# A change to a kernel

A Trainium2 kernel in raw Bass. Each change is traced through the code before it is run; then its result is given, and at the end why.

## The inputs

From the reference program:

~~~python
D_MODEL = 1024
BATCH = 1
SEQ = 2048
DEPTH = 2
CHUNK = 64
N_A_LAYERS = DEPTH // 2
N_B_LAYERS = DEPTH - N_A_LAYERS
RET_HEADS = D_MODEL // 256
RET_QK_DIM = D_MODEL // RET_HEADS
RET_V_DIM = 2 * D_MODEL // RET_HEADS
RET_WIDTH = RET_HEADS * RET_V_DIM
RET_IN = 2 * D_MODEL + 2 * RET_WIDTH
ROPE_BASE = 10000.0
SWA_HEADS = 16
SWA_KV_HEADS = 4
SWA_GROUP = SWA_HEADS // SWA_KV_HEADS
SWA_HEAD_DIM = D_MODEL // SWA_HEADS
SWA_WIDTH = SWA_HEADS * SWA_HEAD_DIM
SWA_IN = 2 * SWA_WIDTH
KV_WIDTH = 2 * SWA_KV_HEADS * SWA_HEAD_DIM
WINDOW = 128
WINDOW_CHUNKS = WINDOW // CHUNK
BAND = WINDOW_CHUNKS * CHUNK
REL_BUCKETS = 32
REL_MAX_DIST = 128
DN_ALPHA = (2 * DEPTH) ** 0.25
DN_BETA = (8 * DEPTH) ** -0.25
LN_EPS = 1e-5
GN_EPS = 1e-5
NEG_INF = -1e30
kernel_name = "yoco_retention_swa_sink_hybrid"
_drawn_inputs = setup_inputs
def setup_inputs(seed: int = 0) -> dict:
    key = jax.random.key(seed)
    ks = jax.random.split(key, 10)
    x = jax.random.normal(ks[0], (BATCH, SEQ, D_MODEL), jnp.float32)
    ret_w_in = jax.random.normal(ks[1], (N_A_LAYERS, D_MODEL, RET_IN), jnp.float32) * D_MODEL ** -0.5
    ret_w_out = jax.random.normal(ks[2], (N_A_LAYERS, RET_WIDTH, D_MODEL), jnp.float32) * (RET_WIDTH ** -0.5 * DN_BETA)
    swa_w_in = jax.random.normal(ks[3], (N_B_LAYERS, D_MODEL, SWA_IN), jnp.float32) * D_MODEL ** -0.5
    swa_w_out = jax.random.normal(ks[4], (N_B_LAYERS, SWA_WIDTH, D_MODEL), jnp.float32) * (SWA_WIDTH ** -0.5 * DN_BETA)
    swa_w_kv = jax.random.normal(ks[5], (D_MODEL, KV_WIDTH), jnp.float32) * D_MODEL ** -0.5
    swa_sinks = jax.random.normal(ks[6], (N_B_LAYERS, SWA_HEADS), jnp.float32) * 0.5
    rel_bias_table = jax.random.normal(ks[7], (REL_BUCKETS, SWA_HEADS), jnp.float32) * 0.5
    ln_gain = 1.0 + 0.02 * jax.random.normal(ks[8], (DEPTH, D_MODEL), jnp.float32)
    ln_bias = 0.02 * jax.random.normal(ks[9], (DEPTH, D_MODEL), jnp.float32)
    return {"x": x, "ret_w_in": ret_w_in, "ret_w_out": ret_w_out, "swa_w_in": swa_w_in,
            "swa_w_out": swa_w_out, "swa_w_kv": swa_w_kv, "swa_sinks": swa_sinks,
            "rel_bias_table": rel_bias_table, "ln_gain": ln_gain, "ln_bias": ln_bias}
def setup_inputs(seed=0):
    import zlib
    import numpy as np
    out = dict(_drawn_inputs(seed))
    spreads = {}
    factors = {'swa_sinks': 35.358, 'rel_bias_table': 4.176}
    for name, (base, spread) in spreads.items():
        noise = np.random.default_rng([zlib.crc32(name.encode()), seed]).standard_normal(out[name].shape)
        drawn = base * np.exp(spread * noise) if base else spread * noise
        out[name] = __import__('jax').numpy.asarray(drawn.astype(out[name].dtype))
    for name, factor in factors.items():
        out[name] = (out[name] * factor).astype(out[name].dtype)
    return out
~~~

## The kernel

This version passes the check below. Parts that the changes do not touch are left out, as marked.

~~~python
from contextlib import ExitStack
import numpy as np
import concourse.bass as bass
from concourse import mybir
ALU = mybir.AluOpType
ACT = mybir.ActivationFunctionType
AX = mybir.AxisListType
F32 = mybir.dt.float32
F32R = mybir.dt.float32r
P = 128
D = 1024
SEQ = 2048
SB = 512
HT = SB // 2
NS = SEQ // SB
NT = SB // P
KD = D // P
RH, RQ, RV = 4, 256, 512
RW = RH * RV
CHUNK = 64
NCH = SB // CHUNK
HEADS, KVH, HD = 16, 4, 64
KVC = KVH * HD
# ... lines 24 to 41 left out
PAIRS = []
# ... lines 43 to 53 left out
VG = 4
RO, KV = 72, 100
Q0, Q1, G0, G1, SO = 104, 108, 112, 116, 120
# ... lines 57 to 72 left out
def prior(s, p, m):
    c = m // 2
    n = FILLS[c].index(p)
    in_turn = PAIRS[FILLS[c][n - 1]][0] != "kv"
    return 2 * (s * len(FILLS[c]) + n) - int(in_turn and m % 2 == 0)
# ... lines 78 to 83 left out
AHEAD, LOAD_AHEAD = 3, 4
# ... lines 85 to 91 left out
def ahead(g, n=AHEAD):
    return REAL[RING[g] + n] if g in RING and RING[g] + n < len(REAL) else NS * NP
def before(g, n):
    return REAL[RING[g] - n] if RING[g] >= n else -1
def plain(s, p):
    return s < PLAIN_BLOCKS and p in PLAIN
def plain_head(H):
    return H % RH == 0 and H // RH < PLAIN_BLOCKS
# ... lines 100 to 103 left out
LOADED, SPLITS = [], []
for _g in range(NS * NP):
    LOADED.append(0 if vacant(_g) else (LOADED[before(_g, LS)] if RING[_g] >= LS else 0) + 16 * loads(_g))
    SPLITS.append((SPLITS[-1] if SPLITS else 0) + (not vacant(_g)))
def n_state(n):
# ... lines 109 to 127 stand in the diff
NU = len(UNITS)
STEPS = NU + 3
# ... lines 130 to 150 left out
def build(nc, a):
    with ExitStack() as ctx:
        base = [(nc.sbuf_base + 31) // 32 * 32]
        def at(name, shape, off, dt=F32):
            return nc.alloc_sbuf_tensor_at(name, shape, dt, offset=off)
        def reserve(nbytes):
            off = base[0]
# ... lines 158 to 162 left out
        KB = 1024
        X = reserve(64 * KB)
# ... lines 165 to 171 left out
        vt = at("vt", [P, NT, KVC], X + 29 * KB)
# ... lines 173 to 175 left out
        R = reserve(32 * KB)
# ... lines 177 to 195 left out
        W = reserve(LS * 4 * KB)
        stage = at("stage", [P, LS, 2, 512], W)
        w_lo = at("w_lo", [P, LS, 2, 512], W, F32R)
        Z = reserve(16 * KB)
        v_raw = at("v_raw", [P, NT, RV], Z)
        v_lo = at("v_lo", [P, NT, RV], Z, F32R)
        v_hi = at("v_hi", [P, NT, RV], Z + 8 * KB, F32R)
        r_out = at("r_out", [P, NT, RV], Z + 8 * KB)
        z = at("z", [P, NT, D], Z)
# ... lines 205 to 211 stand in the diff
        onehot = at("onehot", [BUCKETS, NREL], G + 1 * KB)
        brow = sb("brow", [HEADS, NREL])
        state = sb("state", [P, 2, 2, RV])
        QT, KT = reserve(4 * KB), reserve(4 * KB)
        qrT = at("qrT", [P, 2, SB], QT)
        krT = at("krT", [P, 2, SB], KT)
        sum_hi = [at(f"sum_hi{i}", [P, 4, HT], off, F32R) for i, off in enumerate((QT, KT))]
        KK = reserve(4 * KB)
# ... lines 220 to 245 left out
        accs = ctx.enter_context(nc.psum_tensor("accs", [P, 4, 512], F32))
        acc = [accs[:, m, :] for m in range(4)]
        bank = [None] * 4 + [ctx.enter_context(nc.psum_tensor(f"bank{i}", [P, 512], F32)) for i in range(4, 8)]
        def signal(name):
            return ctx.enter_context(nc.semaphore(name))
        w_loaded = [signal(f"w_loaded{i}") for i in range(LS)]
        w_hi_made, w_split, products = signal("w_hi_made"), signal("w_split"), signal("products")
        x_free, y_free = signal("x_free"), signal("y_free")
        acc_free = [x_free, x_free, y_free, y_free]
        rope_loaded = signal("rope_loaded")
        x_loaded = [signal(f"x_loaded{w}") for w in range(4)]
        res_loaded = [signal(f"res_loaded{t}") for t in range(NT)]
        gb_loaded, kv_moved = signal("gb_loaded"), signal("kv_moved")
        stored = [signal(f"stored{i}") for i in range(2)]
# ... lines 260 to 267 stand in the diff
        sums_stored = [signal(f"sums_stored{i}") for i in range(2)]
        t_made = signal("t_made")
# ... lines 270 to 274 left out
        x1_turned, x1_hi_made, x1_split = signal("x1_turned"), signal("x1_hi_made"), signal("x1_split")
# ... lines 276 to 284 left out
        ln_dve, ln_pool = signal("ln_dve"), signal("ln_pool")
# ... lines 286 to 295 left out
        bias_made, bias_copied, bias_spread = signal("bias_made"), signal("bias_copied"), signal("bias_spread")
# ... lines 297 to 308 left out
        REP = CHUNK * NREL
# ... lines 310 to 313 left out
        def wait_stored(eng, n):
            eng.wait_ge(t_stored[T_BUF[n]], 16 * T_NTH[n])
# ... lines 316 to 337 left out
        def bias_band(j, kvh):
            off = (4 * kvh + 2 * j) * REP + CHUNK - 1
# ... lines 340 to 342 left out
        def x_part(s, u, i):
# ... lines 344 to 386 left out
        def _(sp):
# ... lines 388 to 408 left out
            def store(s, t):
                sp.wait_ge(ln_dve, 8 * s + NT + t + 1)
# ... lines 411 to 440 left out
            for s in range(NS):
                for p in range(NP):
                    load_pair(ahead(s * NP + p, LOAD_AHEAD))
                    to_load = s + 1 if p >= SO else s
                    if 0 < to_load < NS and p in SUM_LOADS:
                        n = SUM_LOADS[p]
                        sp.wait_ge(products, used(to_load * NP - 1 if p < SO else s * NP + (SO + 9 if n == 0 else SO + 7)))
# ... lines 448 to 475 left out
                    if p in (RO + 10, RO + 12):
                        t = 2 + (p - RO - 10) // 2
                        sp.wait_ge(turned, 16 * (s + 1))
                        sp.dma_start(z[:, t, :], x_rows[s * SB + t * P:s * SB + (t + 1) * P, :])\
                            .then_inc(res_loaded[t], 16)
                    if p in (RO + 14, RO + 19):
                        i = (p - RO - 14) // 5
                        sp.wait_ge(gated, 16 * (s + 1))
                        sp.dma_start(gb[:, i, :], a[("ln_gain", "ln_bias")[i]][0].partition_broadcast(P))\
                            .then_inc(gb_loaded, 16)
                    if p == KV:
                        if s == 0:
                            sp.wait_ge(bias_spread, 16)
# ... lines 489 to 491 left out
                                             bias_band(i, kvh)).then_inc(bias_loaded, 16)
# ... lines 493 to 498 stand in the diff
                        for m in range(4):
                            sp.wait_ge(acc_free[m], emptied(s, KV, m))
                        sp.wait_ge(carried, s + 1)
                        lo, hi = slice(0, CHUNK), slice(CHUNK, P)
                        for src, dst, par in ((lo, hi, 0), (hi, lo, 1)):
                            sp.dma_start(kT[dst, par:KVH:2, CHUNK:], kT[src, par:KVH:2, CHUNK:]).then_inc(kv_moved, 16)
                        sp.dma_start(vs[hi, :, :], vt[lo, :, :]).then_inc(kv_moved, 16)
                        sp.dma_start(vs[lo, 1:NT, :], vt[hi, 0:NT - 1, :]).then_inc(kv_moved, 16)
# ... lines 507 to 516 left out
        def _(pe):
            def mm3(dst, lhs, rhs, start, stop, reopened=False):
                mm = nc.tensor.matmul
                mm(dst, lhs[0], rhs[0], start=start, stop=False, skip_group_check=reopened)
                mm(dst, lhs[0], rhs[1], start=False, stop=False, skip_group_check=reopened)
                return mm(dst, lhs[1], rhs[0], start=False, stop=stop, skip_group_check=reopened)
            def weights(g, u, cols=slice(0, 512)):
                return w_hi[:, RING[g] % HS, u, cols], w_lo[:, RING[g] % LS, u, cols]
            def wait_weights(g):
                pe.wait_ge(w_split, SPLITS[g])
            def x1_tile(k, cols):
                return x1_hi[:, k, cols], x1_lo[:, k, cols]
            def plain_pair(s, p, u):
                kind, c, _, i = PAIRS[p]
# ... lines 531 to 625 left out
            def turn_x1(s, t):
# ... lines 627 to 629 left out
                pe.wait_ge(ln_dve, 8 * s + t + 1)
                for g in range(2):
                    u = 2 * t + g
                    if u >= 4:
                        pe.wait_ge(x1_split, 8 * s + u - 3)
                    turn(bank[4 + u % 4], z[:, t, g * 512:(g + 1) * 512], x1_turned)
# ... lines 636 to 663 stand in the diff
                    values(2, k)
                for k in range(KD):
                    if k % 4 == 0:
                        pe.wait_ge(x1_split, 8 * s + 6 + k // 4 + 1)
                    mm = values(3, k)
                mm.then_inc(products, 1)
                for k in range(KD):
                    done = [keys(0, 1, k), keys(1, 1, k)]
                    if k == KD - 1:
# ... lines 673 to 691 left out
            def retain(H, t):
# ... lines 693 to 695 left out
                if t == 0:
                    if plain_head(H):
                        pe.wait_ge(x_free, emptied(H // RH, VG, 1))
# ... lines 699 to 702 left out
                if t == 2:
                    s, h = divmod(H, RH)
                    if plain_head(H):
                        pe.wait_ge(y_free, emptied(s, VG + 2, 3))
# ... lines 707 to 712 left out
                values = (v_hi[:, t, :], v_lo[:, t, :])
# ... lines 714 to 725 left out
            def attend(s, k):
                if k < NU:
                    g, c = UNITS[k]
                    if k == 0:
                        pe.wait_ge(kv_moved, 80 * (s + 1))
                        pe.wait_ge(x1_split, 8 * (s + 1))
                    if c == 0:
                        for m in range(4):
                            pe.wait_ge(acc_free[m], emptied(s, Q1 if g else Q0, m))
# ... lines 735 to 811 left out
        def _(act):
            copy = nc.scalar.activation
            def make_hi(g):
                if g >= NS * NP or vacant(g):
                    return
                act.wait_ge(w_loaded[RING[g] % LS], LOADED[g])
                need(act, products, used(before(g, HS)))
                copy(w_hi[:, RING[g] % HS], stage[:, RING[g] % LS], ACT.Copy).then_inc(w_hi_made, 1)
# ... lines 820 to 823 left out
            def split_x(s, w):
                act.wait_ge(x_loaded[w], 16 * (s + 1))
                if s > 0:
                    act.wait_ge(products, used((s - 1) * NP + SO + (3 if w < 2 else 5)))
                copy(x_pair(w, 0), x_rows_of(s, w), ACT.Copy).then_inc(x_hi, 1)
# ... lines 829 to 838 left out
            def split_ro(s, n):
                q, b = RO_PARTS[n]
                if q == "P1":
                    act.wait_ge(r_copied, 16 * s + 8)
                    act.wait_ge(products, used(s * NP + 3 * HEAD + VG + 1))
                elif q == "P2":
                    act.wait_ge(r_copied, 16 * s + (14 if b else 12))
                    act.wait_ge(products, used(s * NP + 3 * HEAD + VG + 5))
                elif q == "P6":
                    act.wait_ge(r_summed, 8 * s + (S2B if b else S1A))
                    act.wait_ge(products, used(s * NP + 3 * HEAD + VG + 9))
                elif q == "P5":
                    act.wait_ge(r_summed, 8 * s + (S1B if b else S1A))
                    act.wait_ge(products, used(s * NP + 3 * HEAD + VG + 13))
                elif q == "P7":
                    act.wait_ge(r_summed, 8 * s + S3B)
                    act.wait_ge(products, used(s * NP + RO + 3))
                elif q == "P3":
                    act.wait_ge(r_summed, 8 * s + (S4B if b else S4A))
                    act.wait_ge(products, used(s * NP + RO + 7))
                else:
                    act.wait_ge(r_copied, 16 * (s + 1))
                    act.wait_ge(products, used(s * NP + RO + 11))
                copy(ro_dest(n, 0), ro_source(n), ACT.Copy).then_inc(ro_hi, 1)
            def split_so(s, n):
                q = SO_PARTS[n][0]
                hi, _, src = so_view(n)
# ... lines 866 to 868 left out
                elif q == "P2":
                    act.wait_ge(og_dve, 3 * s + n)
                    act.wait_ge(products, used(s * NP + SO - 1))
                elif q in ("P6", "P5", "P7", "P3"):
                    act.wait_ge(o_summed, 4 * s + {"P6": 2, "P5": 3, "P7": 1, "P3": 4}[q])
                    act.wait_ge(products, used(s * NP + SO - 1))
# ... lines 875 to 907 left out
            def square_z(s, t):
                act.wait_ge(z_shifted, NT * s + t + 1)
# ... lines 910 to 916 left out
            def turn_x1_hi(s, t):
                for g in range(2):
                    u = 2 * t + g
                    act.wait_ge(x1_turned, 8 * s + u + 1)
                    if t == 0:
                        act.wait_ge(products, used(s * NP + RO + 23))
                    copy(x1_hi[:, 4 * g:4 * g + 4, t * P:(t + 1) * P],
                         bank[4 + u % 4][:].rearrange("p (e n) -> p e n", e=4), ACT.Copy).then_inc(x1_hi_made, 1)
            for w in range(4):
                split_x(0, w)
                if w < AHEAD:
                    make_hi(w)
            for s in range(NS):
                for p in range(NP):
# ... lines 931 to 937 stand in the diff
                        split_x(s, 2)
                        split_x(s, 3)
# ... lines 940 to 944 left out
                    if h < RH and j < VG:
# ... lines 946 to 956 left out
                        if j == 3:
# ... lines 958 to 961 left out
                            copy(qrT[:], accs[:, 0:2, :], ACT.Copy).then_inc(x_free, 2)
                    if h < RH and j >= VG:
# ... lines 964 to 967 left out
                        if v == 1 and not plain_head(H):
# ... lines 969 to 971 left out
                            act.wait_ge(products, full(s, p, 1))
                            copy(v_raw[:, 0:2, :], accs[:, 0:2, :], ACT.Copy).then_inc(x_free, 2)
# ... lines 974 to 981 stand in the diff
                            if s == 0:
                                act.wait_ge(xs_split, 4)
                            else:
                                act.wait_ge(stored[0], 32 * s)
                                act.wait_ge(stored[1], 32 * s)
                                act.wait_ge(ln_dve, 8 * s)
                            need(act, dstate_full, 8 * H)
                            need(act, turned, 4 * H)
                            act.wait_ge(products, used(s * NP + VG + 2) + 1)
                            copy(v_hi[:, 0:2, :], accs[:, 0:2, :], ACT.Copy).then_inc(v_hi_made, 1)
                            act.wait_ge(products, used(s * NP + VG + 3))
                            copy(v_hi[:, 2:4, :], accs[:, 2:4, :], ACT.Copy).then_inc(v_hi_made, 1)
# ... lines 994 to 1000 left out
                        if plain_head(H):
                            if j - 1 in retain_slots(H)[:2]:
                                t = retain_slots(H).index(j - 1)
                                state_to_hi(H, t + 1)
# ... lines 1005 to 1010 stand in the diff
                                act.wait_ge(products, used(s * NP + VG + 7))
                                copy(sg[:, 2:4, :], accs[:, 2:4, :], ACT.Silu).then_inc(y_free, 4)
                        if not plain_head(H) and v == 5:
                            need(act, gated, 4 * H)
                            if h == 0:
                                need(act, ln_dve, 8 * s)
                            state_to_hi(H, 0)
                            if h == 0:
                                make_hi(ahead(g))
                            act.wait_ge(products, full(s, p, 1))
                            copy(sg[:, 0:2, :], accs[:, 0:2, :], ACT.Copy).then_inc(x_free, 2)
# ... lines 1022 to 1024 left out
                        if not plain_head(H) and v == 9:
                            for i in range(2):
                                empty(s, p, i, sg[:, 2 + i, :]).then_inc(acc_free[i], 1)
# ... lines 1028 to 1032 left out
                        if not plain_head(H) and v == 11:
# ... lines 1034 to 1036 left out
                            copy(v_hi[:, 2:4, :], accs[:, 0:2, :], ACT.Copy).then_inc(v_hi_made, 1)
# ... lines 1038 to 1061 left out
                    if p == KV + 2:
                        act.wait_ge(products, full(s, KV + 3, 0))
                        for e in range(2):
                            rows = slice(e * HD, (e + 1) * HD)
                            cp = copy(kT[rows, e, CHUNK:], acc[0][rows, :], ACT.Copy)
                        cp.then_inc(acc_free[0], 1)
                        make_hi(ahead(g))
                        make_hi(ahead(g, AHEAD + 1))
                    if s + 1 < NS and p in NEXT_SUMS[:2]:
                        next_sum_hi(s, NEXT_SUMS.index(p))
# ... lines 1072 to 1078 stand in the diff
                                .then_inc(acc_free[m], 1)
                    if p == Q0 + 3:
                        make_hi(ahead(g))
                    for k in range(STEPS):
# ... lines 1083 to 1096 left out
                        if k == first_step(p):
                            make_hi(ahead(g))
                        if k < NU:
                            act.wait_ge(lowest_ready, NU * s + k + 1)
                            need(act, p_inv, NU * s + k)
                            for i in range(4):
                                scores = pr[:, k % 3, i, 0:BAND + 1]
                                exped = copy(scores, scores, ACT.Exp, bias=lowest[:, i:i + 1], scale=-1.0,
# ... lines 1105 to 1111 stand in the diff
                    if s + 1 < NS and p in NEXT_SUMS[2:]:
                        next_sum_hi(s, NEXT_SUMS.index(p))
                    if p == G1 + 3:
                        for m in range(4):
# ... lines 1116 to 1123 stand in the diff
        @block.vector
        def _(dve):
# ... lines 1126 to 1133 left out
            def make_lo(g):
                if g >= NS * NP or vacant(g):
                    return
                dve.wait_ge(w_hi_made, SPLITS[g])
                nc.vector.tensor_tensor(w_lo[:, RING[g] % LS], stage[:, RING[g] % LS], w_hi[:, RING[g] % HS].bitcast(F32),
                                        sub).then_inc(w_split, 1)
            def split_x(s, w):
                dve.wait_ge(x_hi, 4 * s + w + 1)
                nc.vector.tensor_tensor(x_pair(w, 1), x_rows_of(s, w), x_pair(w, 0).bitcast(F32),
                                        sub).then_inc(x_split, 1)
# ... lines 1144 to 1148 left out
            def first_x_sums():
                tt = nc.vector.tensor_tensor
                tt(s3_tmp[:], x_part(0, 0, 0), x_part(0, 0, 1), sub).then_inc(x_summed, 1)
                dve.wait_ge(x_summed, 1)
                tt(s2_tmp[:], x_part(0, 1, 1), s3_tmp[:], sub).then_inc(x_summed, 1)
                dve.wait_ge(x_summed, 2)
                tt(x_part(0, 0, 0), s2_tmp[:], x_part(0, 0, 0), add).then_inc(x_summed, 1)
                tt(x_part(0, 1, 0), x_part(0, 1, 0), s2_tmp[:], sub).then_inc(x_summed, 1)
# ... lines 1157 to 1175 left out
            def begin_t(n):
                b = t_buf[T_BUF[n]]
                dve.wait_ge(t_loaded[T_BUF[n]], 32 * T_NTH[n])
# ... lines 1179 to 1195 left out
            def rope_k_products(H):
# ... lines 1197 to 1204 left out
                nc.vector.tensor_tensor(krT[:], accs[:, 2:4, :], both(2), ALU.mult).then_inc(y_free, 2)
# ... lines 1206 to 1220 left out
            def ro_sum(s, name):
# ... lines 1222 to 1231 left out
                elif name == "S2A":
                    dve.wait_ge(products, used(s * NP + 3 * HEAD + VG + 9))
# ... lines 1234 to 1239 left out
                elif name == "S1A":
                    dve.wait_ge(products, used(s * NP + 3 * HEAD + VG + 13))
# ... lines 1242 to 1304 left out
            def onto_z(s, p, q, t, c, n=2):
# ... lines 1306 to 1308 left out
                nc.vector.scalar_tensor_tensor(out=zs, in0=zs, scalar=ALPHA, in1=ps, op0=ALU.mult, op1=add,
                                               accum_out=total).then_inc(acc_free[bank_of(q, 0)], n)
            def more_z_sum(s, p, q, before, t, c):
                m = bank_of(before, t % 2)
                dve.wait_ge(products, full(s, p, t % 2))
                dve.wait_ge(acc_free[m], emptied(s, first_pair("so", 0, before), m))
                zs, ps = z_and_acc(q, t, c, 1)
                nc.vector.scalar_tensor_tensor(out=zs, in0=zs, scalar=1.0, in1=ps, op0=ALU.mult, op1=add,
                                               accum_out=zsum[:, t, c:c + 1]).then_inc(acc_free[bank_of(q, 0)], 1)
            def centre(s, t):
                for q in ("P2", "P3") if t < 2 else ("P7", "P4"):
                    m = bank_of(q, t % 2)
                    dve.wait_ge(acc_free[m], emptied(s, first_pair("so", 0, q), m))
# ... lines 1322 to 1324 left out
            def more_z(s, p, q, before, t, c, n=2):
                m = bank_of(before, t % 2 + n - 1)
                dve.wait_ge(products, full(s, p, t % 2 + n - 1))
                dve.wait_ge(acc_free[m], emptied(s, first_pair(PAIRS[p][0], 0, before), m))
                zs, ps = z_and_acc(q, t, c, n)
                nc.vector.tensor_tensor(zs, zs, ps, add).then_inc(acc_free[bank_of(q, 0)], n)
            def half_stats(s, kind, q, t, c):
                m = bank_of(q, t % 2)
                dve.wait_ge(acc_free[m], emptied(s, first_pair(kind, 0, q), m))
# ... lines 1334 to 1389 left out
            def ln_scale(t):
                nc.vector.scalar_tensor_tensor(out=z[:, t, 0:512], in0=z[:, t, 0:512], scalar=rstd[:, t:t + 1],
                                               in1=gb[:, 1, 0:512], op0=ALU.mult, op1=add).then_inc(ln_dve, 1)
# ... lines 1393 to 1395 left out
            def ln_bias(s, w, t):
                dve.wait_ge(dve_chain, chain[0])
                dve.wait_ge(rstd_ready, 24 * s + 16 + NT * w + t + 1)
                nc.vector.scalar_tensor_tensor(out=z[:, t, :], in0=z[:, t, :], scalar=rstd[:, t:t + 1],
                                               in1=gb[:, 1, :], op0=ALU.mult, op1=add).then_inc(ln_dve, 1)
            def add_epsilon(s, t):
                dve.wait_ge(z_squared, NT * s + t + 1)
# ... lines 1403 to 1445 left out
            def turn_x1_lo(s, t):
                for g in range(2):
                    u = 2 * t + g
                    ix = (slice(None), slice(4 * g, 4 * g + 4), slice(t * P, (t + 1) * P))
                    dve.wait_ge(x1_hi_made, 8 * s + u + 1)
                    nc.vector.tensor_tensor(x1_lo[ix], bank[4 + u % 4][:].rearrange("p (e n) -> p e n", e=4),
                                            x1_hi[ix].bitcast(F32), sub).then_inc(x1_split, 1)
# ... lines 1453 to 1481 left out
            nc.vector.tensor_scalar(brow[:], bank[7][0:HEADS, 0:NREL], -1.0, None, ALU.mult).then_inc(bias_copied, 1)
# ... lines 1483 to 1485 left out
            for s in range(NS):
                for p in range(NP):
# ... lines 1488 to 1490 left out
                    last_tail = SO + 11 if s == NS - 1 else NP
                    if h < RH and j == VG:
                        rope_k_products(H)
                    score_first = h < RH and j == score_slot(H) + 1
                    if score_first:
# ... lines 1496 to 1502 stand in the diff
                        split_x(s, 3)
                    if p < NT and s > 0:
                        ln_step(s - 1, p)
                    if h < RH and j < VG:
# ... lines 1507 to 1513 left out
                    if h < RH and j >= VG:
# ... lines 1515 to 1519 left out
                        if v == 2:
                            rope_q_sums()
                            if h == 0:
                                make_lo(ahead(g))
                        if not plain_head(H) and v == 3:
                            dve.wait_ge(products, full(s, p, 1))
# ... lines 1526 to 1531 stand in the diff
                            dve.wait_ge(v_hi_made, 2 * H + 1)
                        if plain_head(H) and v == 4:
                            nc.vector.tensor_tensor(v_lo[:, 0:2, :], accs[:, 0:2, :], v_hi[:, 0:2, :].bitcast(F32),
                                                    sub).then_inc(x_free, 2)
                            dve.wait_ge(v_hi_made, 2 * H + 2)
                            nc.vector.tensor_tensor(v_lo[:, 2:4, :], accs[:, 2:4, :], v_hi[:, 2:4, :].bitcast(F32),
                                                    sub).then_inc(y_free, 2)
                            make_lo(ahead(g))
                        elif v == 4:
# ... lines 1541 to 1544 left out
                        if v == 5 and h == 0 and not plain_head(H):
                            make_lo(ahead(g))
                        if plain_head(H) and j - 1 in retain_slots(H)[:2]:
                            after_retain(H, retain_slots(H).index(j - 1))
                        if not plain_head(H) and v == 8:
                            after_retain(H, 0)
                        if not plain_head(H) and v == 10:
                            dve.wait_ge(x_free, emptied(s, first_pair("vg", h, "P7"), 1))
                            nc.vector.tensor_tensor(sg[:, 2:4, :], sg[:, 2:4, :], accs[:, 2:4, :], add)\
# ... lines 1554 to 1559 stand in the diff
                        if not plain_head(H) and v == 13:
                            dve.wait_ge(products, full(s, p, 1))
                            dve.wait_ge(x_free, emptied(s, first_pair("vg", h, "P6"), 1))
                            nc.vector.tensor_tensor(sg[:, 0:2, :], sg[:, 0:2, :], accs[:, 2:4, :], add)\
                                .then_inc(y_free, 2)
                    if p == RO:
                        after_retain(H - 1, 2)
                    if p == RO + 3:
# ... lines 1568 to 1583 left out
                    if p == KV:
                        turn_x1_lo(s, 1)
                        output_sums(s, "ro", KV - 1)
# ... lines 1587 to 1589 left out
                        if s + 1 < NS:
                            sum_parts(s)
# ... lines 1592 to 1598 stand in the diff
                        for e in range(2):
                            rows = slice(e * HD, (e + 1) * HD)
                            cp = nc.vector.tensor_copy(kT[rows, 2 + e, CHUNK:], acc[1][rows, :])
                        cp.then_inc(acc_free[1], 1)
                        make_lo(ahead(g))
                        make_lo(ahead(g, AHEAD + 1))
                    if s + 1 < NS and p in NEXT_SUMS[:2]:
                        next_sum_lo(s, NEXT_SUMS.index(p))
# ... lines 1607 to 1613 stand in the diff
                            nc.vector.tensor_scalar(qT[:, :, 4 * c + m, :],
                                                    acc[m].rearrange("p (c q) -> p c q", q=CHUNK),
                                                    -HD ** -0.5, None, ALU.mult).then_inc(acc_free[m], 1)
                    if p == Q0 + 3:
                        make_lo(ahead(g))
                    if p == Q1 + 3:
                        dve.wait_ge(kv_moved, 80 * (s + 1))
                        nc.vector.tensor_copy(kcar[:], kT[:, :, SB:SB + CHUNK])
                        nc.vector.tensor_copy(vcar[CHUNK:P, :], vt[CHUNK:P, NT - 1, :]).then_inc(carry_saved, 1)
# ... lines 1623 to 1632 left out
                    if p == G1 + 3:
                        dve.wait_ge(o_copied, NU * (s + 1))
                        for n, (c0, j0, j1) in enumerate(((0, 4, 6), (0, 6, 8), (4, 4, 8))):
                            m = (1, 3, 3)[n]
                            dve.wait_ge(acc_free[m], emptied(s, G1, m))
                            og = qT[:, c0:c0 + 4, j0:j1, :]
                            nc.vector.tensor_tensor(og, og, sgT[:, c0:c0 + 4, j0:j1, :], ALU.mult).then_inc(og_dve, 1)
# ... lines 1640 to 1646 stand in the diff
                        s2v = s2_tmp[:].rearrange("p j (c q) -> p j c q", q=CHUNK)
                        s3v = s3_tmp[:].rearrange("p j (c q) -> p j c q", q=CHUNK)
                        if p == SO:
# ... lines 1650 to 1652 left out
                        elif p == SO + 2:
# ... lines 1654 to 1659 left out
                        nc.vector.tensor_tensor(out_, x, y, op).then_inc(o_summed, 1)
                    if p == last_tail:
# ... lines 1662 to 1669 stand in the diff
                        if (in_block, end) == (s, p):
                            end_t(n)
        @block.gpsimd
        def _(pool):
# ... lines 1674 to 1680 left out
            def load_t(n, in_block, at_slot):
                b = T_BUF[n]
                if 0 < at_slot < RO:
# ... lines 1684 to 1690 stand in the diff
                    pool.dma_start(t_buf[b][:, u], raw_set(n)[:, u]).then_inc(t_loaded[b], 16)
            def store_t(n):
                pool.wait_ge(t_made, T_RANK[n])
                pool.dma_start(t_prep[n], t_buf[T_BUF[n]][:].rearrange("p u j n -> p (u j) n"))\
                    .then_inc(t_stored[T_BUF[n]], 16)
            def load_part(s, n):
# ... lines 1697 to 1701 left out
                pool.wait_ge(products, used((s - 1) * NP + RO + 14 + 3 * n))
# ... lines 1703 to 1705 left out
            def inverse_root(n, i):
# ... lines 1707 to 1712 left out
                else:
                    pool.wait_ge(ln_dve, 8 * s + i + 1)
# ... lines 1715 to 1749 left out
            for s in range(NS):
                for p in range(NP):
# ... lines 1752 to 1755 left out
                    if p == 30 and s == 0:
                        pool.wait_ge(bias_copied, 1)
# ... lines 1758 to 1789 left out
                    if p in (G1, G1 + 1):
                        cs_ = slice(0, 4) if p == G1 else slice(4, 8)
                        pool.wait_ge(o_copied, NU * s + NCH)
                        for m in range(4):
                            pool.wait_ge(acc_free[m], emptied(s, G0, m))
# ... lines 1795 to 1846 left out
~~~

## The check

Each version is built for the chip and then run in the instruction-level simulator with its race detector on. The run must end, and the outputs must be finite and agree with the reference within bounds. A version can fail by a data race, a semaphore race, a deadlock, NaN or inf, wrong values, a read of memory that it has not written, or a refusal by the build. The simulator fills memory that was never written with NaN and refuses most reads of bytes that still belong to an earlier tile.

## Change 1, to the kernel above

~~~diff
--- before.py
+++ after.py
@@ -109,19 +109,23 @@
     return n + 1 - min(n // 4 + 1, RH)
 T_SETS = 28
 RO_SET, SO_SET = 16, 24
-T_PLAN = [(4, 0, 0, -1, 4, 4), (5, 1, 0, -1, 5, 5), (6, 2, 0, 1, 6, 6), (7, 3, 0, 2, 7, 7), (8, 0, 0, 6, 9, 10),
-          (9, 1, 0, 7, 11, 11), (10, 2, 0, 8, 18, 18), (11, 3, 0, 9, 19, 19), (12, 0, 0, 12, 19, 19), (13, 1, 0, 13, 20, 20),
-          (14, 2, 0, 20, 29, 31), (15, 1, 0, 22, 31, 34), (16, 3, 0, 21, 36, 36), (17, 2, 0, 33, 37, 37),
-          (18, 3, 0, 38, 47, 49), (19, 2, 0, 39, 49, 52), (20, 3, 0, 51, 54, 54), (21, 2, 0, 54, 56, 56),
-          (22, 3, 0, 56, 65, 65), (23, 3, 0, 67, 72, 72),
-          (24, 0, 0, 88, 100, 100), (25, 1, 0, 88, 104, 104), (26, 2, 0, 100, 106, 106), (27, 3, 0, 100, 109, 109),
-          (0, 0, 1, 88, 100, 100), (1, 1, 1, 88, 104, 104), (2, 2, 1, 100, 106, 106), (3, 3, 1, 100, 109, 109)]
+T_PLAN = [(4, 4, 0, -1, 4, 4), (5, 0, 0, -1, 5, 5), (6, 1, 0, -1, 6, 6), (7, 2, 0, 1, 8, 8), (8, 3, 0, 2, 10, 10),
+          (9, 1, 0, 8, 11, 11), (10, 0, 0, 7, 18, 18), (11, 2, 0, 11, 19, 19), (12, 3, 0, 12, 20, 20), (13, 1, 0, 18, 21, 21),
+          (14, 2, 0, 22, 31, 31), (15, 1, 0, 25, 34, 34), (16, 3, 0, 23, 36, 36), (17, 2, 0, 35, 38, 38),
+          (18, 2, 0, 41, 47, 49), (19, 3, 0, 39, 52, 52), (20, 2, 0, 53, 55, 55), (21, 3, 0, 55, 57, 57),
+          (22, 3, 0, 61, 66, 66), (23, 3, 0, 70, 73, 73),
+          (24, 0, 0, 88, 100, 100), (25, 2, 0, 100, 104, 104), (26, 3, 0, 100, 106, 106), (27, 4, 0, 103, 109, 109),
+          (0, 0, 1, 88, 100, 100), (1, 2, 1, 100, 104, 104), (2, 3, 1, 100, 106, 106), (3, 4, 1, 103, 109, 109)]
 T_BUF = {n: b for n, b, _, _, _, _ in T_PLAN}
 T_RANK = {n: i + 1 for i, (n, _, _, _, _, _) in enumerate(T_PLAN)}
 T_NTH = {n: [x[1] for x in T_PLAN[:T_RANK[n]]].count(b) for n, b, _, _, _, _ in T_PLAN}
-LATE_SETS = [[n for n, _, in_block, load, _, _ in T_PLAN if in_block == s and load >= 88] for s in range(NS)]
+T_LAST_EARLY = [n for n, buf, _, load, _, _ in T_PLAN if buf == 4 and load < RO][-1]
+def late_sets(s, *bufs):
+    return [n for n, buf, in_block, load, _, _ in T_PLAN if in_block == s and load >= 88 and buf in bufs]
 def score_slot(H):
     return VG + 2 if plain_head(H) else VG + 5
+def late_lo(H):
+    return () if plain_head(H) else (VG + 3, VG + 11)
 def retain_slots(H):
     return (VG + 4, VG + 5, VG + 6) if plain_head(H) else (VG + 7, VG + 10, VG + 13)
 UNITS = [(0, c) for c in range(NCH)] + [(1, c) for c in range(NCH)]
@@ -205,7 +209,7 @@
         xbuf_first = at("xbuf_first", [P, KD, SB], Z)
         G = reserve(8 * KB)
         t_buf = [at(f"t_buf{i}", [P, 2, 2, 512], off)
-                 for i, off in enumerate((R, R + 8 * KB, R + 16 * KB, R + 24 * KB))]
+                 for i, off in enumerate((R, R + 8 * KB, R + 16 * KB, R + 24 * KB, G))]
         sg = at("sg", [P, NT, RV], G)
         gb = at("gb", [P, 2, D], G)
         table = at("table", [BUCKETS, HEADS], G)
@@ -260,8 +264,8 @@
         bias_loaded = signal("bias_loaded")
         state_stored = [signal(f"state_stored{i}") for i in range(2)]
         state_loaded = [signal(f"state_loaded{i}") for i in range(2)]
-        t_loaded = [signal(f"t_loaded{i}") for i in range(4)]
-        t_stored = [signal(f"t_stored{i}") for i in range(4)]
+        t_loaded = [signal(f"t_loaded{i}") for i in range(5)]
+        t_stored = [signal(f"t_stored{i}") for i in range(5)]
         sums_loaded = [signal(f"sums_loaded{i}") for i in range(4)]
         parts_loaded, parts_summed = signal("parts_loaded"), signal("parts_summed")
         sums_hi, sums_split = signal("sums_hi"), signal("sums_split")
@@ -493,6 +497,8 @@
                     if p in (G1, G1 + 2):
                         i = (p - G1) // 2
                         sp.wait_ge(ln_dve, 8 * s + NT)
+                        for n in late_sets(s, 4):
+                            wait_stored(sp, n)
                         sp.dma_start(gb[:, i, :], a[("ln_gain", "ln_bias")[i]][1].partition_broadcast(P))\
                             .then_inc(gb_loaded, 16)
                     if p == KV + 6:
@@ -636,28 +642,45 @@
             def kv_block(s):
                 g0 = s * NP + KV
                 def values(t, k):
-                    return mm3(acc[2 + t // 2][:, (t % 2) * KVC:(t % 2 + 1) * KVC], x1_tile(k, slice(t * P, (t + 1) * P)),
+                    return mm3(acc[2 + t % 2][:, (t // 2) * KVC:(t // 2 + 1) * KVC], x1_tile(k, slice(t * P, (t + 1) * P)),
                                weights(g0 + k // 2, k % 2, slice(KVC, 512)), k == 0, k == KD - 1)
+                def value_part(t, k, x_part, w_part, start, stop):
+                    x = x1_tile(k, slice(t * P, (t + 1) * P))[x_part]
+                    w = weights(g0 + k // 2, k % 2, slice(KVC, 512))[w_part]
+                    nc.tensor.matmul(acc[2 + t][:, 0:KVC], x, w, start=start, stop=stop)
                 def keys(m, i, k):
                     w = weights(g0 + k // 2, k % 2, slice(m * P, (m + 1) * P))
                     return mm3(acc[m][:, i * HT:(i + 1) * HT], w, x1_tile(k, slice(i * HT, (i + 1) * HT)),
                                k == 0, k == KD - 1)
                 turn_x1(s, 1)
-                pe.wait_ge(acc_free[2], prior(s, KV, 2))
+                for m in (2, 3):
+                    pe.wait_ge(acc_free[m], prior(s, KV, m))
+                for t in range(2):
+                    for k in range(KD):
+                        if t == 0 and k % 2 == 0:
+                            pe.wait_ge(w_hi_made, SPLITS[g0 + k // 2])
+                        if k % 4 == 0:
+                            pe.wait_ge(x1_hi_made, 8 * s + 2 * t + k // 4 + 1)
+                        value_part(t, k, 0, 0, k == 0, False)
+                for k in range(KD):
+                    if k % 4 == 0:
+                        pe.wait_ge(x1_split, 8 * s + k // 4 + 1)
+                    value_part(0, k, 1, 0, False, False)
                 for t in range(2):
                     for k in range(KD):
                         if t == 0 and k % 2 == 0:
                             wait_weights(g0 + k // 2)
-                        if k % 4 == 0:
-                            pe.wait_ge(x1_split, 8 * s + 2 * t + k // 4 + 1)
-                        values(t, k)
+                        value_part(t, k, 0, 1, False, t == 0 and k == KD - 1)
+                for k in range(KD):
+                    if k % 4 == 0:
+                        pe.wait_ge(x1_split, 8 * s + 2 + k // 4 + 1)
+                    value_part(1, k, 1, 0, False, k == KD - 1)
                 for m in range(2):
                     pe.wait_ge(acc_free[m], prior(s, KV, m))
                     for k in range(KD):
                         keys(m, 0, k)
                 turn_x1(s, 2)
                 turn_x1(s, 3)
-                pe.wait_ge(acc_free[3], prior(s, KV, 3))
                 for k in range(KD):
                     if k % 4 == 0:
                         pe.wait_ge(x1_split, 8 * s + 4 + k // 4 + 1)
@@ -931,7 +954,7 @@
                     g = s * NP + p
                     h, j = divmod(p, HEAD)
                     H = RH * s + h
-                    hi_behind = h < RH - 1 and j == VG + 9 or p in (VG + 3, VG + 4 if plain(s, p) else VG + 5, RO + 8, KV - 1, KV + 2, KV + 3, Q0 + 3)
+                    hi_behind = h < RH and (j == VG + 3 or h < RH - 1 and j == VG + 9) or p in (SO + 10, SO + 12, VG + 4 if plain(s, p) else VG + 5, RO + 8, KV - 1, KV + 2, KV + 3, Q0 + 3)
                     if first_step(p) is None and not hi_behind:
                         make_hi(ahead(g))
                     if p == 0 and s > 0:
@@ -974,8 +997,7 @@
                         if v == 3:
                             act.wait_ge(q_roped, H + 1)
                             copy(qr_hi[:], qrT[:], ACT.Copy).then_inc(q_hi_made, 1)
-                            if h == 0:
-                                make_hi(ahead(g))
+                            make_hi(ahead(g))
                         if v == 2 and plain_head(H):
                             state_to_hi(H, 0)
                         if v == 4 and plain_head(H):
@@ -1005,6 +1027,8 @@
                                 norm_r(H, t)
                             if v == 8:
                                 act.wait_ge(bias_copied, 1)
+                                if s == 0:
+                                    wait_stored(act, T_LAST_EARLY)
                                 need(act, gated, 4 * H)
                                 act.wait_ge(products, used(s * NP + VG + 6) + 1)
                                 copy(sg[:, 0:2, :], accs[:, 0:2, :], ACT.Silu).then_inc(x_free, 6)
@@ -1072,7 +1096,7 @@
                     if p in (Q0 + 3, Q1 + 3):
                         c = int(p == Q1 + 3)
                         if c == 0:
-                            for n in LATE_SETS[s][:2]:
+                            for n in late_sets(s, 0, 1):
                                 wait_stored(act, n)
                         for m in (0, 1):
                             empty(s, p - 3, m, qT[:, :, 4 * c + m, :], scale=-HD ** -0.5, last=p)\
@@ -1105,7 +1129,7 @@
                                              accum_out=rsum[:, i:i + 1])
                             exped.then_inc(p_exped, 1)
                         if p == G0 + 3 and step_place(k)[1] == 0:
-                            for n in LATE_SETS[s][2:]:
+                            for n in late_sets(s, 2, 3):
                                 wait_stored(act, n)
                             for m in range(4):
                                 empty(s, G0, m, sgT[:, :, m, :], ACT.Silu, last=p).then_inc(acc_free[m], 1)
@@ -1116,8 +1140,10 @@
                             empty(s, G1, m, sgT[:, :, 4 + m, :], ACT.Silu, last=p).then_inc(acc_free[m], 1)
                     for n in SO_SPLITS.get(p, ()):
                         split_so(s, n)
-                    if p in (SO + 10, SO + 12) and s + 1 < NS:
-                        split_x(s + 1, (p - SO - 10) // 2)
+                    if p in (SO + 10, SO + 12):
+                        if s + 1 < NS:
+                            split_x(s + 1, (p - SO - 10) // 2)
+                        make_hi(ahead(g))
                     if p == NP - 1 and s == NS - 1:
                         for t in range(NT - 1):
                             norm_last_z(t)
@@ -1496,7 +1522,7 @@
                         evacuate_score(H, 0)
                         make_lo(ahead(g))
                     if first_step(p) is None and p not in (VG + 2, VG + 4 if plain(s, p) else VG + 5, RO + 8, RO + 24, KV - 2, KV - 1, KV + 2, KV + 3, Q0 + 3)\
-                            and not score_first and p < SO:
+                            and not (score_first or h < RH and j in late_lo(H)) and p < SO:
                         make_lo(ahead(g))
                     if p == 0 and s > 0:
                         split_x(s, 2)
@@ -1526,6 +1552,7 @@
                             dve.wait_ge(x_free, emptied(s, first_pair("vg", h, "P1"), 1))
                             nc.vector.tensor_tensor(v_raw[:, 0:2, :], v_raw[:, 0:2, :], accs[:, 2:4, :], add)\
                                 .then_inc(y_free, 2)
+                            make_lo(ahead(g))
                         if v == 4:
                             dve.wait_ge(q_hi_made, H + 1)
                             nc.vector.tensor_tensor(qr_lo[:], qrT[:], qr_hi[:].bitcast(F32), sub).then_inc(q_split, 1)
@@ -1554,6 +1581,7 @@
                                 .then_inc(y_free, 2)
                         if not plain_head(H) and v == 11:
                             after_retain(H, 1)
+                            make_lo(ahead(g))
                             dve.wait_ge(v_hi_made, 2 * H + 2)
                             nc.vector.tensor_tensor(v_lo[:, 2:4, :], accs[:, 0:2, :], v_hi[:, 2:4, :].bitcast(F32),
                                                     sub).then_inc(x_free, 2)
@@ -1592,7 +1620,8 @@
                     if p == KV + 1:
                         nc.vector.tensor_copy(kT[:, :, 0:CHUNK], kcar[:]).then_inc(carried, 1)
                         dve.wait_ge(products, full(s, KV, 0))
-                        nc.vector.tensor_copy(vt[:].rearrange("p (m t) n -> p m (t n)", m=2), accs[:, 2:4, :])\
+                        nc.vector.tensor_copy(vt[:].rearrange("p (t m) n -> p m t n", m=2),
+                                              accs[:, 2:4, :].rearrange("p m (t n) -> p m t n", t=2))\
                             .then_inc(y_free, 2)
                     if p == KV + 2:
                         dve.wait_ge(products, full(s, KV + 3, 1))
@@ -1607,7 +1636,7 @@
                     if p in (Q0 + 3, Q1 + 3):
                         c = int(p == Q1 + 3)
                         if c == 0:
-                            for n in LATE_SETS[s][:2]:
+                            for n in late_sets(s, 0, 1):
                                 wait_stored(dve, n)
                         for m in (2, 3):
                             dve.wait_ge(products, full(s, p, m))
@@ -1640,7 +1669,8 @@
                     if SO <= p:
                         if p < last_tail:
                             output_sums(s, "so", p)
-                        make_lo(ahead(g))
+                        if p not in (SO + 10, SO + 12):
+                            make_lo(ahead(g))
                     for n in SO_SPLITS.get(p, ()):
                         split_so(s, n)
                     if p in (SO, SO + 2, SO + 5):
@@ -1662,8 +1692,10 @@
                         for t in (2, 3):
                             half_stats(s, "so", "P7", t, 1)
                         last_norm(s)
-                    if p in (SO + 10, SO + 12) and s + 1 < NS:
-                        split_x(s + 1, (p - SO - 10) // 2)
+                    if p in (SO + 10, SO + 12):
+                        if s + 1 < NS:
+                            split_x(s + 1, (p - SO - 10) // 2)
+                        make_lo(ahead(g))
                     for n, _, in_block, _, begin, end in T_PLAN:
                         if (in_block, begin) == (s, p):
                             begin_t(n)
@@ -1684,7 +1716,11 @@
                     pool.wait_ge(products, used(at_slot - 1))
                 if T_NTH[n] > 1:
                     pool.wait_ge(t_stored[b], 16 * (T_NTH[n] - 1))
-                if at_slot > RO:
+                if b == 4 and at_slot < 0:
+                    pool.wait_ge(bias_copied, 1)
+                if b == 4 and at_slot > RO:
+                    pool.wait_ge(ln_dve, 8 * in_block + NT)
+                elif at_slot > RO:
                     pool.wait_ge(r_summed, 8 * (in_block + 1))
                     pool.wait_ge(ro_split, 14 * in_block + (10 if b < 2 else 14))
                 for u in range(2):
~~~

### Trace

1. Hunks in order.
 - T_PLAN: 28 sets now use buffers 0 to 4. LATE_SETS becomes `late_sets`; `T_LAST_EARLY` and `late_lo` are new.
 - `t_buf[4]` lies at G, over `sg`, `gb`, `table` and `onehot`. `t_loaded` and `t_stored` grow to 5.
 - SP at G1 and G1+2 waits for the buffer 4 store before loading `gb`.
 - `kv_block`: value tile t goes to bank 2 + t%2, half t//2. Tiles 0 and 1 are split into hi and lo passes, and acc_free[3] is waited for early.
 - ACT: `make_hi` moves at VG+3, SO+10 and SO+12; store waits change.
 - DVE: `make_lo` moves at VG+3, VG+11, SO+10 and SO+12; the `vt` copy is permuted.
 - Pool `load_t`: new waits for b == 4.

2. Does T_PLAN still describe the DVE order, since `T_RANK` counts rows? The end slots in block 0 run 4,5,6,8,10,11,18,19,20,21,31,34,36,38,49,52,55,57,66,73,100,104,106,109, then block 1 has 100,104,106,109. They rise, and no set begins before its predecessor ends, so `pool.wait_ge(t_made, T_RANK[n])` matches.

3. Is any buffer reloaded before its store can be issued?
 - Buffer 0: set 5 ends 5, set 10 loads 7.
 - Buffer 1: 6 ends 6, 9 loads 8; 9 ends 11, 13 loads 18; 13 ends 21, 15 loads 25.
 - Buffer 2: 7 ends 8, 11 loads 11; 11 ends 19, 14 loads 22; 14 ends 31, 17 loads 35; 17 ends 38, 18 loads 41; 18 ends 49, 20 loads 53.
 - Buffer 3: ends 10,20,36,52,57,66 precede loads 12,23,39,55,61,70.
 - Every reload waits for `16 * (T_NTH[n] - 1)`, a full DMA count, which the Trainium skill's DMA page requires before data counts as landed. Closed. Last early ends by buffer are 18, 34, 55, 73 against 19, 34, 56, 72. Only buffer 3 ends later, by one slot; the writer of R there is left out.

4. Buffer 4 size: 2*2*512*4 = 8 KiB, exactly `G = reserve(8 * KB)`. Set 4 loads at slot -1 over `table` and `onehot`. Who last reads those? The bias matmul into bank 7, read by the instruction that increments `bias_copied`. Pool waits for `bias_copied` 1, which follows that matmul. That increment precedes the DVE slot loop, so it needs no weight set. Whether Pool's own preamble feeds the bias before this wait is in lines left out.

5. When is G overwritten next? In block 0 the first `sg` write visible is ACT at v == 8 (slot 12). `T_LAST_EARLY` filters buf 4 and load < 72: only set 4, so ACT waits for t_stored[4] >= 16. Set 4 ends at slot 4 and needs nothing from ACT slot 12. `gb` comes at RO+14 behind `gated`. Closed.

6. Sets 27 and 3 load G at slot 103. Live there is `gb` for the first layer norm. Pool waits for `ln_dve, 8 * in_block + NT`, the count that SP uses before replacing `gb`. Can that hang? DVE at KV+1 waits for `full(s, KV, 0)`, incremented after `values(3, k)`, which needs x1_split of tile 3 and hence ln_dve 8s+4. So the norm must complete before DVE passes slot 101, and slot 103 is later. Pool's `inverse_root` calls serving it are left out by slot, but DVE depends on them no later than slot 101.
 The set ends at 109; SP at 116 waits for t_stored[4] >= 32 (48 in block 1). Blocks 2 and 3 get an empty list. Closed.

7. Late buffers in R. ACT and DVE at 107 write `qT` after `late_sets(s, 0, 1)`: set 24 or 0, ended at 100. ACT at 115 writes `sgT` after bufs 2 and 3: sets 25 and 26, ended at 104 and 106. Sets 25 and 26 load at 100 behind ro_split 14s+14. Nothing late lands in buffer 1. Closed.

8. KV arithmetic. `mm3` sums hi·hi, hi·lo, lo·hi. For t=0 the passes are (0,0), (1,0), (0,1), stopping at k=7 of the last. For t=1 they are (0,0), (0,1), (1,0), stopping at k=7 of the last. Each product appears once; start is only k=0 of the first pass. Tile 2 starts in bank 2 columns 256:512 after tile 0 has stopped. The PSUM page says that start clears the whole bank's bits but no data, so tile 0 stays. Tiles 1 and 3 in bank 3 are the same. No two groups are open in one bank.

9. KV waits. The hi pass for t=0, k=4 needs w_hi_made SPLITS[g0+2] and x1_hi_made 8s+2. ACT's hi count follows u = 2t+g, so 8s+2 means tile 0, g=1: correct. For t=1, k=7 it is 8s+4. The lo pass uses x1_split 8s+1, 8s+2 and then 8s+3, 8s+4; w_lo uses `wait_weights` for all four pairs while t is 0, which covers t=1.

10. Does waiting early for bank 3 lock? `acc_free[2]` and `acc_free[3]` are both `y_free`; the second wait is at most one count higher. The final emptying appears to be `output_sums` on DVE at RO+23, before `turn_x1_lo(s, 1)`. PE issues `turn_x1(s, 1)` before the wait, so the wait does not hold DVE at `turn_x1_lo(s, 1)` either. Those sums also complete z for tiles 0 and 1, which `turn_x1(s, 1)` needed anyway. The body of `output_sums` is left out, but no cycle appears.

11. `vt` copy: destination "(t m)" gives tile 2t+m; source bank m, half t. Tile 3 is bank 3 half 1, agreeing with 2 + 3%2 and 3//2. The operands are [P,2,2,256] FP32, one PSUM input on VectorE, legal.

12. Moved `make_hi`. At j == VG+3 every head is behind and calls once in `v == 3`, after `q_roped`. Could DVE sit in `make_lo` before supplying q_roped? For h=0 plain, DVE's `make_lo` at VG+3 already relied on ACT's hi after q_roped, so q_roped is given by v == 2's `rope_q_sums`; that call is shared by all heads. Closed.

13. Moved `make_lo`. Non-plain heads skip VG+3 and VG+11 at the slot start and call once inside. At VG+3 the products wait is for pair p, whose lo was made three live pairs ago. At VG+11, lo through VG+13 exists while `after_retain(H, 1)` waits for work at VG+10. The call precedes the v_hi_made wait. No cycle.

14. SO+10 and SO+12: ACT's `split_x` waits for products through SO+3 and x_loaded; weights through SO+12 are already hi. DVE waits for x_hi, which ACT supplies before its own `make_hi`. In block 3 no split runs, and the last tail at SO+11 comes after the SO+10 call, as it came before the SO+12 call formerly. Counts stay one per slot.

15. Forecast: no fault found. The riskiest new access is the set 27 load into G over `gb`, closed by `pool.wait_ge(ln_dve, 8 * in_block + NT)` and, on the other side, by SP's `late_sets(s, 4)` wait. Residual risk is in left-out lines: Pool's preamble order and the writers of R near slot 73.

Verdict before the run: it passes the check (chance of passing: 80 in 100).

### Result

The version passed the check.

## Why change 1 passed

A near version failed with a data race:

~~~text
RaceCondition: Single-core race (core 0)
WRITE(sg_95) without proper synchronization with prior op WRITE(t_buf4_94) that updates t_loaded4 to 16, but this WRITE only waited on t_loaded4 >= 0. The prior op is SDMA packets on SWDGE queue 0 (qPoolDynamic) engines 0,1,2,3,4,5,6,7,8,9,10,11,12,13,14,15 (#17 on engine 0).
Prior Instruction I-23922 :  PL DMACopy wait:S[products]>=26 out=[dt.float32@t_buf4_94_set:[[2048, 128], [512, 2], [1, 512]]] in=[dt.float32@ret_w_in_set+2362368:[[6144, 128], [2048, 2], [1, 512]]] queue=qPoolDynamic mode=Copy oob_is_err=True cce_op=AluOpType.bypass single_packet=False ant_dge_precooked=False  update:S[t_loaded4]+=16
[cut]
~~~

From that version to this one (the hunks that bear on the fault; one other is left out):

~~~diff
--- before.py
+++ after.py
@@ -110,9 +110,9 @@
 T_SETS = 28
 RO_SET, SO_SET = 16, 24
-T_PLAN = [(4, 0, 0, -1, 4, 4), (5, 1, 0, -1, 5, 5), (6, 2, 0, 1, 8, 8), (7, 3, 0, 2, 10, 10), (8, 0, 0, 7, 11, 11),
-          (9, 1, 0, 8, 18, 18), (10, 2, 0, 10, 19, 19), (11, 4, 0, 9, 20, 20), (12, 3, 0, 18, 21, 21), (13, 1, 0, 21, 31, 31),
-          (14, 2, 0, 22, 34, 34), (15, 4, 0, 23, 36, 36), (16, 3, 0, 25, 37, 37), (17, 2, 0, 37, 39, 39),
-          (18, 4, 0, 38, 49, 49), (19, 3, 0, 39, 52, 52), (20, 2, 0, 43, 54, 54), (21, 4, 0, 53, 56, 56),
-          (22, 3, 0, 55, 57, 57), (23, 4, 0, 60, 70, 70),
+T_PLAN = [(4, 4, 0, -1, 4, 4), (5, 0, 0, -1, 5, 5), (6, 1, 0, -1, 6, 6), (7, 2, 0, 1, 8, 8), (8, 3, 0, 2, 10, 10),
+          (9, 1, 0, 8, 11, 11), (10, 0, 0, 7, 18, 18), (11, 2, 0, 11, 19, 19), (12, 3, 0, 12, 20, 20), (13, 1, 0, 18, 21, 21),
+          (14, 2, 0, 22, 31, 31), (15, 1, 0, 25, 34, 34), (16, 3, 0, 23, 36, 36), (17, 2, 0, 35, 38, 38),
+          (18, 2, 0, 41, 47, 49), (19, 3, 0, 39, 52, 52), (20, 2, 0, 53, 55, 55), (21, 3, 0, 55, 57, 57),
+          (22, 3, 0, 61, 66, 66), (23, 3, 0, 70, 73, 73),
           (24, 0, 0, 88, 100, 100), (25, 2, 0, 100, 104, 104), (26, 3, 0, 100, 106, 106), (27, 4, 0, 103, 109, 109),
           (0, 0, 1, 88, 100, 100), (1, 2, 1, 100, 104, 104), (2, 3, 1, 100, 106, 106), (3, 4, 1, 103, 109, 109)]
@@ -486,6 +486,4 @@
                         i = (p - RO - 14) // 5
                         sp.wait_ge(gated, 16 * (s + 1))
-                        if s == 0:
-                            wait_stored(sp, T_LAST_EARLY)
                         sp.dma_start(gb[:, i, :], a[("ln_gain", "ln_bias")[i]][0].partition_broadcast(P))\
                             .then_inc(gb_loaded, 16)
@@ -1030,4 +1028,6 @@
                             if v == 8:
                                 act.wait_ge(bias_copied, 1)
+                                if s == 0:
+                                    wait_stored(act, T_LAST_EARLY)
                                 need(act, gated, 4 * H)
                                 act.wait_ge(products, used(s * NP + VG + 6) + 1)
~~~

The easiest place to break is `t_buf[4]` at G, over `sg`, `gb`, `table` and `onehot`. Before slot RO of block 0 it holds only set 4, loaded at slot -1 and ended at slot 4; set 27 follows at slot 103. ACT first writes `sg` at v == 8, slot 12, after `wait_stored(act, T_LAST_EARLY)`, that is `t_stored[4]` at 16. That wait covers the load, the DVE work and the store.

The near version's first row on buffer 4 was `(11, 4, 0, 9, 20, 20)`. Its load at slot 9 was still live at slot 12, and further sets followed in the same buffer, up to set 23 ending at 70. Its only early wait sat on SP before `gb`, so nothing ordered the `sg` writes. The message fits: `WRITE(sg_95)` against `WRITE(t_buf4_94)`, which takes t_loaded4 to 16, the first DMA on that buffer, while the write "only waited on t_loaded4 >= 0". The pair is therefore likely set 11's load (I-23922) and ACT's `sg` copy at slot 12; the message does not name the second instruction.

The deciding rule comes from the code and the message: two tiles on the same bytes, used by different engines or DMAs, need the last use of one ordered before the first write of the other, here by a completed-semaphore chain. The new plan together with the ACT wait supplies it.

The trace in hindsight. The forecast was right. Step 5 decided it: `T_LAST_EARLY` is set 4 alone, and ACT waits for its store before the slot 12 write of `sg`. Step 15 ranked the set 27 load over `gb` as riskiest, while the near run failed on the early overlap with `sg` that step 5 had closed. Step 10 ("appears to be") leaned on the unseen body of `output_sums`, and step 12 on that of `rope_q_sums`. Steps 3 and 4 left the R writer near slot 73 and the Pool preamble open. The pass settles those doubts, along with the suspected waits cycles, for the simulator; chip behaviour was not run.

To carry over. When a staging buffer is laid over another tile's bytes, list each slot span in which the plan holds it and compare it with every read and write of the overlaid tiles. Then check that the first such writer's own engine waits for the store, not only a later writer on another queue.
